# A change to a kernel

A Trainium2 kernel in Tile. Each change is traced through the code before it is run; then its result is given, and at the end why.

## The inputs

From the reference program:

~~~python
D_MODEL = 1024
BATCH = 1
SEQ = 1024
DEPTH = 1
HEAD_DIM = 64
D_ATTN = D_MODEL // 2
D_RWKV = D_MODEL - D_ATTN
N_Q_HEADS = D_ATTN // HEAD_DIM
N_KV_HEADS = max(1, N_Q_HEADS // 4)
Q_PER_KV = N_Q_HEADS // N_KV_HEADS
D_KV = N_KV_HEADS * HEAD_DIM
WINDOW = 128
BLOCK = 128
N_BUCKETS = 32
MAX_DISTANCE = 128
N_RWKV_HEADS = D_RWKV // HEAD_DIM
LORA_DECAY = 64
LORA_ICLR = 64
LORA_GATE = 128
RWKV_COLS = 3 * D_RWKV + LORA_DECAY + LORA_ICLR + LORA_GATE
RWKV_SPLITS = (D_RWKV, 2 * D_RWKV, 3 * D_RWKV, 3 * D_RWKV + LORA_DECAY, 3 * D_RWKV + LORA_DECAY + LORA_ICLR)
D_IN = D_ATTN + 2 * D_KV + RWKV_COLS
D_FF = 4 * D_MODEL
CONV_WIDTH = 3
NORM_EPS = 1e-6
GN_EPS = 64e-5
NEG_INF = -1e30
CHUNK = 64
D_MIX = D_MODEL
GLA_W = D_MIX // 2
GLA_HEADS = 4
GLA_DV = GLA_W // GLA_HEADS
GLA_DK = GLA_DV // 2
GLA_QK_W = GLA_HEADS * GLA_DK
GLA_GATE_RANK = 16
GLA_GATE_TAU = 16.0
HGRN_W = D_MIX // 4
HGRN_HEADS = 4
HGRN_DV = HGRN_W // HGRN_HEADS
HGRN_DK = 64
SB_HEADS = 4
def setup_inputs(seed=0):
    out = dict(first_inputs(seed))
    for name, value in second_inputs(seed + 1).items():
        if name != "x":
            out[name + "_2"] = value
    return out
def setup_inputs(seed=0):
    import zlib
    import numpy as np
    out = dict(_drawn_inputs(seed))
    spreads = {}
    factors = {'norm_mix_post': 3.331,
     'norm_ffn_pre': 3.561,
     'norm_ffn_post': 43.399,
     'sinks': 26.303,
     'ln_x_g': 3.662,
     'ln_x_b': 3.699,
     'conv_b': 3.426,
     'b_ada_2': 5.946,
     'w_gla_gate2_2': 3.281,
     'b_gla_gate_2': 8.0,
     'gla_norm_w_2': 72.068,
     'hgrn_norm_w_2': 96.241}
    for name, (base, spread) in spreads.items():
        noise = np.random.default_rng([zlib.crc32(name.encode()), seed]).standard_normal(out[name].shape)
        drawn = base * np.exp(spread * noise) if base else spread * noise
        out[name] = __import__('jax').numpy.asarray(drawn.astype(out[name].dtype))
    for name, factor in factors.items():
        out[name] = (out[name] * factor).astype(out[name].dtype)
    return out
~~~

## The kernel

This version passes the check below. Parts that the changes do not touch are left out, as marked.

~~~python
from contextlib import ExitStack
import concourse.bass as bass
import concourse.tile as tile
from concourse import mybir
from concourse._compat import with_exitstack
F32 = mybir.dt.float32
F32R = mybir.dt.float32r
AF = mybir.ActivationFunctionType
ALU = mybir.AluOpType
PSUM = bass.MemoryType.PSUM
DRAM = bass.MemoryType.DRAM
X = mybir.AxisListType.X
NT = 1024
D = 1024
HALF = 512
Q = 256
NFF = 32
EXP_HALF = 0.6065306597126334
AY = 1.33
RP = 0.9
LATE = 0
RG, AG, RS, AS = 1, 0, 1, 0
RF, RAT, RFF, RR, RE = 1, 1.131, 1.15, 1.5, 1
TB, MB, RH, YS1, YS2 = 3, 1, 1.5, 1.2, 1.7
YL, YT, YB, YC = 1.2, 2.5, 2.7, 3.6
HEAD, RB, G1, Y1, Y2 = [0, 2, 4, 14], 1.144, 3, 12.5, 9.309
NPRE = 16
R1, R2, R3 = 1.0, 0.7, 0.7
# ... lines 29 to 34 stand in the diff
C_ID, C_BLK, C_GT = 0, 128, 256
C_ONES2 = 384
C_SCAN = 386
C1_END = C_SCAN + 512
C_TRI, C_STRICT, C_NEG = C1_END, C1_END + 128, C1_END + 256
C_LV = C1_END + 384
C3_END = C_LV + 320
C_ANTI = C3_END
C_HOT = C_ANTI + 128
C_END = C_HOT + 383
_P = [("mix", 14), ("w0", 4), ("a0", 4), ("k_k", 4), ("k_a", 4), ("r_k", 4), ("ln_g", 4), ("ln_b", 4),
      ("sinks", 8), ("gb", 2), ("gnw", 1), ("hnw", 1), ("lb", 2), ("c", 8),
      ("cw0", 64), ("cw1", 64), ("cw2", 64), ("cb", 64)]
P_OFF = {}
_o = 0
for _n, _w in _P:
    P_OFF[_n] = (_o, _w)
    _o += _w
P_END = _o
P1_END = P_OFF["cw0"][0]
@with_exitstack
def tile_hybrid_blocks(ctx: ExitStack, tc: tile.TileContext, a: dict, out: bass.AP):
    nc = tc.nc
    V, S, G, T, SY = nc.vector, nc.scalar, nc.gpsimd, nc.tensor, nc.sync
    def pool(name, bufs, space=None, stack=ctx, side="left"):
        kw = {} if space is None else {"space": space}
        if space is not DRAM:
            kw.update(side=side, reuse_waits="tile")
        return stack.enter_context(tc.tile_pool(name=name, bufs=bufs, **kw))
    def act(out, in_, func, **kw):
        S.activation(out=out, in_=in_, func=func, **kw)
    def tt(out, in0, in1, op, eng=None):
        (eng or V).tensor_tensor(out=out, in0=in0, in1=in1, op=op)
    def stt(out, in0, scalar, in1, op0, op1):
        V.scalar_tensor_tensor(out=out, in0=in0, scalar=scalar, in1=in1, op0=op0, op1=op1)
    def ts(out, in0, s1, op0, s2=None, op1=None, eng=None):
        kw = {} if op1 is None else {"op1": op1}
        (eng or V).tensor_scalar(out=out, in0=in0, scalar1=s1, scalar2=s2, op0=op0, **kw)
    DQ = SY
    PE0, PE1 = V, V
    ADD, SUB, MUL, MAX, MIN = ALU.add, ALU.subtract, ALU.mult, ALU.max, ALU.min
    cst = pool("cst", 1)
    hp = pool("hp", 1)
    wp = pool("wp", 3)
    xp = pool("xp", 1)
    sm = pool("sm", 2)
    dr = pool("dr", 1, DRAM)
    psg = pool("psg", 2, PSUM)
    C = cst.tile([128, C1_END], F32, name="C")
    P = cst.tile([128, P1_END], F32, name="P")
    first = [xp.tile([128, D], F32, tag="xt", name="xt", bufs=2) for _ in range(2)]
    for i in range(2):
        SY.dma_start(out=first[i], in_=a["x"][i * 128:(i + 1) * 128, :])
        if i == 0:
            SY.dma_start(out=C[:, 0:128], in_=a["consts"][:, 0:128])
            gbc0 = xp.tile([128, D], F32, tag="gbc", name="gbc", bufs=1)
            SY.dma_start(out=gbc0, in_=a["norm_mix_pre"].broadcast_to([128, D]))
    def cc(off, n=128, p=128):
        return C[0:p, off:off + n]
    ident = cc(C_ID)
    def prm(name, j=0, n=1):
        o, w = P_OFF[name]
        return P[:, o + j:o + j + n]
    half_c = cst.tile([128, 16], F32, name="half_c")
    V.memset(half_c, -0.5)
    one_c = cst.tile([128, 1], F32, name="one_c")
    V.memset(one_c, 1.0)
    def rpow(dst, src):
        G.tensor_tensor(out=dst, in0=src, in1=half_c[0:src.shape[0], 0:src.shape[1]], op=ALU.pow)
# ... lines 104 to 121 stand in the diff
            for l, r in ((wl, rh), (wh, rl), (wh, rh)):
                T.matmul(out=ps, lhsT=l, rhs=r, start=(first and n == 0), stop=(last and n == 3 * len(wk) - 1))
# ... lines 124 to 133 stand in the diff
        hi = hp.tile([128, 8, HALF], F32R, tag="hi", name="hi")
        lo = hp.tile([128, 8, HALF], F32R, tag="lo", name="lo")
        return hi, lo
    def run(gen):
        for _ in gen:
            pass
    clock = [0.0]
    class Stream:
        def __init__(self, gen, rate=1.0, ahead=0):
            self.gen, self.rate, self.t, self.live, self.ahead = gen, rate, clock[0], True, ahead
        def step(self):
            if not self.ahead:
                return next(self.gen)
            with tc.high_priority(offset=self.ahead):
                return next(self.gen)
    def weave(*main, also=()):
        streams = list(main) + list(also)
        while any(s.live for s in main):
            for s in sorted((s for s in streams if s.live), key=lambda s: s.t):
                try:
                    c = s.step()
                except StopIteration:
                    s.live = False
                    break
                if c is not None:
                    clock[0] = s.t
                    s.t += c * s.rate
                    break
                s.t = max(s.t, clock[0])
            else:
                raise AssertionError("all wait")
    def bcast_load(src):
        t = xp.tile([128, D], F32, tag="gbc", name="gbc", bufs=1)
        SY.dma_start(out=t, in_=src.broadcast_to([128, D]))
        return t
    def rstd_of(xt, junk):
        ss = sm.tile([128, 1], F32, tag="ss", name="ss")
        act(junk, xt, AF.Square, accum_out=ss)
# ... lines 172 to 176 left out
    def rstd_halves(xt):
        ss = sm.tile([128, 2], F32, tag="ss2", name="ss2")
        for b in range(2):
            junk = wp.tile([128, 512], F32, tag="mk", name="junk", bufs=2)
# ... lines 181 to 187 left out
    def xt_load(src):
        t = xp.tile([128, D], F32, tag="xt", name="xt", bufs=2)
        SY.dma_start(out=t, in_=src)
# ... lines 191 to 193 left out
    def to_h(xs, i, hi, lo):
        for kk in range(2):
# ... lines 196 to 200 left out
            act(h, ps, AF.Copy)
            tt(lo[:, 4 * kk:4 * kk + 4, i * 128:(i + 1) * 128], ps, h.bitcast(F32), SUB)
    x1_d = [dr.tile([128, D], F32, name=f"x1_{i}") for i in range(8)]
    x2_d = [dr.tile([128, D], F32, name=f"x2_{i}") for i in range(8)]
    p1, p1a, pra = ExitStack(), ExitStack(), ExitStack()
    rc = pool("rc", 1, stack=p1)
    psr = pool("psr", 1, PSUM, stack=p1)
    psc = pool("psc", 1, PSUM, stack=p1)
    at = pool("at", 2, stack=p1a, side="right")
    psa = pool("psa", 2, PSUM, stack=p1a, side="right")
    rw = pool("rw", 1, stack=pra)
    def psa_t(shape):
        return psa.tile(shape, F32, tag="a", name="a_ps")
    z_d = [dr.tile([2, 128, HALF], F32, name=f"z_d{h}") for h in range(2)]
    q_d = [dr.tile([4, 128, HALF], F32, name=f"q_d{h}") for h in range(2)]
    rkv_d = [[dr.tile([4, 128, HALF], F32, name=f"rkv_d{h}_{w}") for w in range(3)] for h in range(2)]
    mix_d = [dr.tile([8, 128, HALF], F32, name=f"mix_d{h}") for h in range(2)]
# ... lines 218 to 226 left out
    V.memset(carry, 0.0)
    St = cst.tile([128, 4, 64], F32, name="St")
    V.memset(St, 0.0)
    TT = rc.tile([64, 16, 64], F32, name="TT")
    G.memset(TT, 0.0)
    rb = cst.tile([33, 8], F32, name="rb")
    V.memset(rb, NEG)
    def tables():
        SY.dma_start(out=P, in_=a["params"][:, 0:P1_END])
        SY.dma_start(out=C[:, 128:], in_=a["consts"][:, 128:C1_END])
        SY.dma_start(out=wlora, in_=a["w_lora"])
        SY.dma_start(out=wgate, in_=a["w_gate_up"])
# ... lines 239 to 241 left out
        SY.dma_start(out=rb[0:32, :], in_=a["rel_bias"])
        ctmp = xp.tile([128, 511], F32, tag="xs", name="ctmp", bufs=2)
        SY.dma_start(out=ctmp, in_=a["consts"][:, C_ANTI:C_END])
# ... lines 245 to 247 left out
        V.tensor_copy(seq, seq_ps)
        seq_d = dr.tile([8, 383], F32, name="seq_d")
        SY.dma_start(out=seq_d, in_=seq)
        for b in range(2):
# ... lines 252 to 254 left out
            for c in range(2):
                bp = psa_t([128, 2, 256])
                T.matmul(out=bp, lhsT=ctmp[:, 0:128], rhs=hk[:, 2 * c:2 * c + 2, :], start=True, stop=True)
                V.tensor_copy(bias[:, 4 * b + 2 * c:4 * b + 2 * c + 2, :], bp)
    def pre1(half, gbc):
        for i in range(4):
# ... lines 261 to 268 left out
            normed[half].append(xs)
    normed = [[], []]
    def proj1(half):
        if half == 0:
            pre1(0, gbc0)
        hi, lo = new_h()
# ... lines 275 to 279 left out
        def shifted(u, dst, ps):
# ... lines 281 to 283 left out
            if half == 0:
                V.tensor_copy(carry[:, u:u + 1], ps[:, HALF - 1:HALF])
        order = [0, 1] + list(range(8, 20)) + [2, 3, 4, 5, 6, 7]
        for n, u in enumerate(order):
            if half == 0 and n == NPRE:
                pre1(1, gbc0)
            ps = gemm_unit(a["w_in"][u], hi, lo)
# ... lines 291 to 303 left out
            elif u >= 4:
                act(ev, ps, AF.Copy, scale=0.125)
                SY.dma_start(out=q_d[half][u - 4], in_=ev)
            elif u == 2:
                act(kT[:, half * HALF:(half + 1) * HALF], ps, AF.Copy)
            else:
                act(ev, ps, AF.Copy)
# ... lines 311 to 313 left out
                V.tensor_copy(vtok[:, 4 * half:4 * half + 4, :], vp)
# ... lines 315 to 320 left out
    def after(what):
        while what not in done1:
            yield None
    def bc(ap, n):
        return ap.unsqueeze(2).to_broadcast([ap.shape[0], ap.shape[1], n])
# ... lines 326 to 330 left out
        return psr.tile(shape, F32, tag="ra", name="ra")
    def psb_r(shape):
        return psr.tile(shape, F32, tag="rb", name="rb_")
    rws = {}
    def rwkv_a(e, dbl):
# ... lines 336 to 339 left out
        def tmp(nm, shape=(128, 4, 128)):
            return rw.tile(list(shape), F32, tag="t2", name=nm, bufs=7)
        def keep(nm, shape):
            return rw.tile(shape, F32, name=nm, bufs=dbl)
        z = rw.tile([128, 2, 128], F32, name="z", bufs=1 + dbl)
        SY.dma_start(out=z, in_=z_d[half][:, :, tok].rearrange("a p t -> p a t"))
        r, k = tmp("r"), tmp("k")
        SY.dma_start(out=k, in_=rkv_d[half][1][:, :, tok].rearrange("j p t -> p j t"))
        SY.dma_start(out=r, in_=rkv_d[half][0][:, :, tok].rearrange("j p t -> p j t"))
        l_d = dr.tile([32, 32, 32], F32, tag="l_d", name="l_d", bufs=2)
        x_d = dr.tile([32, 32, 32], F32, tag="x_d", name="x_d", bufs=2)
# ... lines 351 to 363 left out
        V.tensor_tensor_scan(out=flat(E), data0=cc(C_SCAN, 512), data1=flat(sgw), initial=0.0, op0=MUL, op1=ADD)
# ... lines 365 to 369 left out
        tt(kk, k, bc(prm("k_k", 0, 4), 128), MUL, G)
# ... lines 371 to 378 left out
        V.tensor_copy(q8(sq), bc(rn, 64))
# ... lines 380 to 384 left out
        if dbl == 2 and e > 1:
            yield from after(("c", e - 2))
# ... lines 387 to 398 left out
        V.tensor_copy(EC, q8(E)[:, :, 63:64])
# ... lines 400 to 407 left out
        tt(r, r, bc(prm("r_k", 0, 4), 128), MUL, G)
# ... lines 409 to 413 left out
        for b in range(2):
# ... lines 415 to 420 left out
            for h in range(2):
                tt(MT[:, 4 * b:4 * b + 4, h, :], gps[h], cc(C_GT).unsqueeze(1).to_broadcast([128, 4, 128]), MUL)
# ... lines 423 to 428 left out
        for b in range(2):
# ... lines 430 to 432 left out
            act(UV[:, 4 * b:4 * b + 4, :], tp, AF.Copy)
# ... lines 434 to 436 left out
            act(BKt[:, 4 * b:4 * b + 4, :], tp, AF.Copy)
# ... lines 438 to 440 left out
    def rwkv_b(e, dbl):
        yield from after(("a", e))
# ... lines 443 to 448 left out
        G.memset(XT, 0.0)
        for g in range(4):
            G.memset(flat(XT[32 * g:32 * g + 32])[:, g:256:36], 1.0)
# ... lines 452 to 463 left out
        V.transpose(out=XQ[0:32], in_=TT[0:32, :, 0:32])
# ... lines 465 to 470 left out
        for b in range(2):
            act(XQ[32:64, 8 * b:8 * b + 8], qp[32 + 64 * b:64 + 64 * b], AF.Copy)
# ... lines 473 to 478 left out
        for b in range(2):
            act(TT[0:32, 8 * b:8 * b + 8, 32:64], qp[64 * b:64 * b + 32], AF.Copy)
# ... lines 481 to 485 left out
        act(AR[:, :, 1, :], ap_, AF.Copy)
# ... lines 487 to 495 left out
        for b in range(2):
            W0.append(rw.tile([64, 8, 64], F32, tag="W0" if dbl == 2 else "t3", name="W0", bufs=2))
            V.tensor_copy(W0[b], wp_[64 * b:64 * b + 64])
# ... lines 499 to 503 left out
        for b in range(2):
            act(flat(UV[0:64, 4 * b:4 * b + 4, :]), flat(yp[64 * b:64 * b + 64]), AF.Copy)
        yield 4
        done1.add(("b", e))
    def rwkv_c(e, dbl):
        yield from after(("b", e))
# ... lines 510 to 513 left out
        def tmp(nm, shape=(128, 4, 128)):
            return rw.tile(list(shape), F32, tag="t3", name=nm, bufs=2)
# ... lines 516 to 547 left out
        for h in range(2):
            V.tensor_reduce(out=mu[:, :, h], in_=ou[h][:, 0], axis=X, op=ADD)
        ts(mu, mu, 1.0 / 64, MUL)
        og, o2 = tmp("og", (128, 8, 64)), tmp("o2", (128, 8, 64))
        for h in range(2):
            tt(og[:, h:8:2, :], ou[h][:, 0], mu[:, :, h].to_broadcast([128, 4, 64]), SUB)
        act(o2, og, AF.Square)
        vr = sm.tile([128, 8, 1], F32, tag="vr", name="vr")
        V.tensor_reduce(out=vr, in_=o2, axis=X, op=ADD)
# ... lines 557 to 572 left out
        SY.dma_start(out=mix_d[half][4:8, :, tok].rearrange("a p t -> p a t"), in_=oT)
        done1.add(("c", e))
        yield 5
    def attention(qd):
        half, off = divmod(qd, 2)
        yield from need1(half, *range(2, 8))
        for b in range(2):
# ... lines 580 to 589 left out
            for w in (0, 2):
                sps = [psa_t([128, 2, 256]) for _ in range(2)]
# ... lines 592 to 595 left out
                for g in range(2):
                    st = at.tile([128, 2, 256], F32, tag="st", name="st", bufs=4)
                    for i in range(2):
                        h = 4 * g + w + i
                        V.tensor_tensor_reduce(out=st[:, i, ko:], in0=sps[g][:, i, ko:], in1=bias[:, h, ko:], scale=1.0,
                                               scalar=NEG, op0=ADD, op1=MAX, accum_out=mx[:, h:h + 1])
                    sc.append(st)
# ... lines 603 to 611 left out
            def spread(w):
# ... lines 613 to 617 left out
                if n:
                    act(pt, tp, AF.Copy)
                else:
                    act(pt[:, :, 1, :], tp[:, :, 1, :], AF.Copy)
# ... lines 622 to 643 left out
            V.reciprocal(out=rc.rearrange("p a b -> p (a b)"), in_=sums)
# ... lines 645 to 650 left out
            act(av, tp, AF.Copy)
# ... lines 652 to 654 left out
    def mix_parts(src, t0, hi, lo, ks):
        n = hi.shape[2]
        ks = list(ks)
        while ks:
# ... lines 659 to 663 left out
            m = wp.tile([128, HALF // n, n], F32, tag="mk", name="mixk", bufs=2)[:, 0:kn, :]
            SY.dma_start(out=m, in_=src[k:k + kn, :, t0:t0 + n].rearrange("a p t -> p a t"))
            split(hi[:, k:k + kn, :], lo[:, k:k + kn, :], m)
            yield 1
    def row_products(p, hi, lo, wh, wl, k, i, first, last):
        tok = slice(i * 128, i * 128 + 128)
        T.matmul(out=p, lhsT=hi[:, k, tok], rhs=wl, start=first, stop=False)
        T.matmul(out=p, lhsT=lo[:, k, tok], rhs=wh, start=False, stop=False)
        T.matmul(out=p, lhsT=hi[:, k, tok], rhs=wh, start=False, stop=last)
    def out_rows(w, src, t0, hi, lo, pst, y, ks=range(8)):
        ks = list(ks)
        yield from mix_parts(src, t0, hi, lo, ks)
        for c in range(2):
            sl = slice(512 * c, 512 * c + 512)
            ps = [pst([128, 512]) for _ in y]
            for k in ks:
                wh, wl = load_parts(w[k * 128:(k + 1) * 128, sl], [128, 512])
                for i, p in enumerate(ps):
                    row_products(p, hi, lo, wh, wl, k, i, k == ks[0], k == ks[-1])
                yield 0.65 * len(y)
            for yt, p in zip(y, ps):
                act(yt[:, sl], p, AF.Copy)
# ... lines 686 to 691 left out
        SY.dma_start(out=x1_d[t], in_=xt)
# ... lines 693 to 696 left out
    def post_weights(room):
        g_post = bcast_load(a["norm_mix_post"])
        g_ffn = [room() for _ in range(2)]
# ... lines 700 to 717 left out
    attend = Stream(attend_all(), RAT)
    weave(Stream(proj_all(), RF), Stream(stage_a(), R1, AA), Stream(stage_b(), R2, AB), Stream(stage_c(), R3, AC), also=[attend])
    pra.close()
    prb, pq = ExitStack(), ExitStack()
    rw = pool("rw2", 1, stack=prb)
    pqp = pool("pqp", 2, stack=pq)
# ... lines 724 to 729 left out
    def enter():
        yield from after(("att", 1))
        pw = post_weights(lambda: pqp.tile([128, HALF], F32, tag="gf", name="gf"))
        for i in range(0, 4, 2):
            hi, lo = (pqp.tile([128, 8, Q], F32R, name=nm, bufs=1) for nm in ("mh", "ml"))
            y = [pqp.tile([128, D], F32, tag="y", name="y") for _ in range(2)]
# ... lines 736 to 744 left out
    later = Stream(rest(), RR)
    weave(Stream(enter(), RE, AM), attend, also=[later])
# ... lines 747 to 749 left out
    fp = pool("fp", 1, stack=p2, side="right")
    psd = pool("psd", 2, PSUM, stack=p2, side="right")
    CW = fp.tile([128, 4, 64], F32, name="CW")
    SY.dma_start(out=CW, in_=a["params"][:, P1_END:P_END].rearrange("p (w u) -> p w u", w=4))
# ... lines 754 to 756 left out
        return psd.tile(shape, F32, tag="d", name="d")
# ... lines 758 to 760 left out
    def ffn(half, hi, lo):
        acc = accs[half] = fp.tile([128, 8, HALF], F32, name="acc")
        if half == 1:
            w0, w1 = (CW[:, i, :].unsqueeze(2) for i in range(2))
# ... lines 765 to 768 left out
        for g in range(8):
            hs = []
            for f in range(4 * g, 4 * g + 4):
                cv = []
                for u in (2 * f, 2 * f + 1):
                    ps = gemm_unit(a["w_up"][u], hi, lo)
# ... lines 775 to 778 left out
                    if half == 0:
                        V.tensor_copy(car[:, u, :], ps[:, HALF - 2:HALF])
                    else:
                        tt(c[:, 0:2], c[:, 0:2], dcar[:, u, :], ADD)
                    cv.append(c)
# ... lines 784 to 788 left out
                split(hh, hl, cv[0])
                hs.append((hh, hl))
            if g == 7:
                done1.add(("ups", half))
            for d in range(8):
                ps = psd_t([128, HALF])
                gemm(ps, load_w(a["w_down"][g, d]), hs)
                o = acc[:, d, :]
                if g == 0:
                    V.tensor_copy(o, ps)
# ... lines 799 to 802 left out
    def ffn_end(half):
        yield from after(("g", half, 7))
        acc = accs[half]
        g_post = bcast_load(a["norm_ffn_post"])
        for i in range(4):
            t = 4 * half + i
            tp = [psd_t([128, 4, 128]) for _ in range(2)]
# ... lines 810 to 828 left out
    def ada_vectors():
        ones = ap.tile([128, 128], F32, name="ones")
        G.memset(ones, 1.0)
        sc = sm.tile([128, 8], F32, tag="sc", name="sc")
        act(sc, prm("c", 0, 8), AF.Tanh, scale=0.5)
        stt(sc, sc, 1.0, prm("c", 0, 8), ADD, MUL)
        ts(sc, sc, 0.5, MUL)
        def total(w, m):
            bb = ap.tile([128, D], F32, name="wa", bufs=2)
            SY.dma_start(out=bb, in_=a["b_ada"][:, w * D:(w + 1) * D].broadcast_to([128, D]))
            yield YA
            for b in range(2):
                ps = psd_t([128, 512])
                sl = slice(512 * b, 512 * b + 512)
                T.matmul(out=ps, lhsT=ones, rhs=m[:, sl], start=True, stop=True)
                tt(m[:, sl], ps, bb[:, sl], ADD)
            if w == 1:
                ts(m, m, 1.0, ADD)
            SY.dma_start(out=ada_d[w], in_=m[0:1, :])
            yield YA
        for w in range(3):
            m = ap.tile([128, D], F32, name="adam")
            for k in range(8):
                wt = ap.tile([128, D], F32, name="wa", bufs=2)
                SY.dma_start(out=wt, in_=a["w_ada"][k * 128:(k + 1) * 128, w * D:(w + 1) * D])
                if k == 0:
                    ts(m, wt, sc[:, 0:1], MUL)
                else:
                    stt(m, wt, sc[:, k:k + 1], m, MUL, ADD)
                yield YA
            yield from total(w, m)
    ada_d = [dr.tile([1, D], F32, name=f"ada_d{w}") for w in range(3)]
    def pre2(t, xs, scale1, shift):
        xt = xt_load(x2_d[t])
        r = rstd_of(xt, xs)
        stt(xs, xt, r, scale1, MUL, MUL)
        tt(xs, xs, shift, ADD)
    def pre2_weights():
        shift = shp.tile([128, D], F32, name="shift")
        SY.dma_start(out=shift, in_=ada_d[0].broadcast_to([128, D]))
        return bcast_load(ada_d[1]), shift
# ... lines 870 to 876 stand in the diff
        pa.close()
        yield from after(("c", 7))
        prb.close()
        p1.close()
# ... lines 881 to 886 stand in the diff
        def room():
            return (hb.tile([128, 8, HALF], F32R, tag="hi", name="hi2"), hb.tile([128, 8, HALF], F32R, tag="lo", name="lo2"))
        py = ExitStack()
        yp = pool("yp", 1, stack=py)
        y = [yp.tile([128, D], F32, name=f"y{i}") for i in range(4)]
        hi, lo = room()
        yield from out_rows(a["w_out"], mix_d[1], 0, hi, lo, ps_x, y)
        pw = post_weights(lambda: yp.tile([128, HALF], F32, tag="gf", name="gf", bufs=2))
        h2.extend(room())
        for i in range(4):
            post_mix(4 + i, y[i], *pw)
            yield 10
        for i in range(4):
            to_h(y[i], i, *h2)
            yield 5
        done1.add("h2")
        py.close()
        yield 0.1
        yield from after(("g", 1, G1))
        w = pre2_weights()
        nxt.extend(new_h())
        py = ExitStack()
        yp = pool("yp", 1, stack=py)
        y = [yp.tile([128, D], F32, name=f"y{i}") for i in range(4)]
        for i in range(4):
            pre2(i, y[i], *w)
            yield Y1
        for i in range(4):
            to_h(y[i], i, *nxt)
            yield Y2
        py.close()
        run(proj2(0))
        for c in units(0, HEAD, ps_x):
            yield c * RB
    def ffn_all():
# ... lines 922 to 928 stand in the diff
    qk_d = [[dr.tile([2, 128, HALF], F32, name=f"qk_d{h}_{j}") for j in range(4)] for h in range(2)]
    v_d = [[dr.tile([HALF, 512 if w == 0 else 256], F32, name=f"v_d{h}_{w}") for w in range(2)] for h in range(2)]
    gate_d = [dr.tile([8, 128, HALF], F32, name=f"gate_d{h}") for h in range(2)]
    qc_d = [dr.tile([2, 128, HALF], F32, name=f"qc_d{h}") for h in range(2)]
    mix2_d = [dr.tile([8, 128, HALF], F32, name=f"mix2_d{h}") for h in range(2)]
    lra_t = {}
    done = set()
    GL, ST, HG = [0, 2, 4, 8, 9, 1, 3, 10, 11], [22, 20, 26, 23, 21, 27], [12, 14, 18, 13, 15, 19]
    ORD = [[9, 8, 1, 3, 10, 11, 16, 12, 18, 13, 15, 19, 22, 20, 26, 23, 21, 27], [0, 2, 4, 16, 22, 20, 12, 14, 9, 8, 18, 1, 3, 15, 23, 13, 26, 11, 21, 27, 10, 19]]
    def values(half, w, hi, lo, pst):
        for i0 in range(0, 4, 2):
            ps = [pst([128, 512]) for _ in range(2)]
            for k in range(8):
                wh, wl = load_parts(a["w_values"][w, k * 128:(k + 1) * 128, :], [128, 512])
                for i, p in enumerate(ps):
                    row_products(p, hi, lo, wh, wl, k, i0 + i, k == 0, k == 7)
                yield 1.3
            for i, p in enumerate(ps):
                r = slice((i0 + i) * 128, (i0 + i) * 128 + 128)
                n = 256 if w else 512
                ev = evp.tile([128, HALF], F32, tag="ev", name="ev")
                act(ev[:, 0:n], p[:, 0:n], AF.Copy)
                SY.dma_start(out=v_d[half][w][r, :], in_=ev[:, 0:n])
                if w:
                    act(Vh[:, 4 * half + i0 + i, :], p[:, 256:512], AF.Copy)
        done.update((half, u) for u in ((16, 17, 24, 25) if w else (4, 5, 6, 7)))
    h3, ready = [], []
    def prepare2():
        yield from need1_x2()
        scale1, shift = pre2_weights()
        for i in range(4):
            if i < 2:
                xs = new_xs()
                pre2(4 + i, xs, scale1, shift)
            else:
                xs = xt_load(x2_d[4 + i])
                r = rstd_halves(xs)
                stt(xs, xs, r, scale1, MUL, MUL)
                tt(xs, xs, shift, ADD)
            ready.append(xs)
            yield 1.5
    def need1_x2():
        for t in range(4, 8):
            yield from after(("x2", t))
    def proj2(half):
        if half == 0:
            hi, lo = nxt
        else:
            hi, lo = new_h()
            for i in range(4):
                with tc.high_priority(offset=AP2):
                    to_h(ready.pop(0), i, hi, lo)
                yield 1
        ps = gemm_unit(a["w_lra"], hi, lo, 16)
# ... lines 983 to 995 stand in the diff
                    hb, lb = 64 * h, 64 - 64 * h
                    kh = Ks[:, u - 22, h, half * HALF:(half + 1) * HALF]
                    act(kh[hb:hb + 64], ps[hb:hb + 64], AF.Copy)
                    tt(kh[lb:lb + 64], ps[hb:hb + 64], kh[hb:hb + 64].bitcast(F32), SUB)
                done.add((half, u))
                yield 5.2
                continue
            if 8 <= u < 14 or 18 <= u < 20 or u >= 26:
                silu(ev, ps)
            else:
                act(ev, ps, AF.Copy, scale=0.125 if u in (0, 1, 20, 21) else 1.0)
            if u < 4:
                dst = qk_d[half][u % 2][u // 2]
            elif u < 12:
                dst = gate_d[half][u - 8]
            elif u < 16:
                dst = qk_d[half][2 + u % 2][(u - 12) // 2]
            elif u < 20:
                dst = gate_d[half][4 + u - 18]
            elif u < 22:
                dst = qc_d[half][u - 20]
            else:
                dst = gate_d[half][6 + u - 26]
            SY.dma_start(out=dst, in_=ev)
            done.add((half, u))
            yield 5.2
    def need(half, *us):
        while not all((half, u) in done for u in us):
            yield None
    LAST = [2, 5, 7]
    EARLY = [k for k in range(8) if k not in LAST]
    wfin, hl_end = [], []
    y1_d = [dr.tile([128, D], F32, name=f"y1_{i}") for i in range(4)]
    def fill():
        yield from units(0, ORD[0][:NP2], psg_t)
        yield from prepare2()
        yield from units(0, ORD[0][NP2:], psg_t)
        yield from proj2(1)
        yield from units(1, ORD[1], psg_t)
        yield from need(0, *(("mix", k) for k in range(8)))
        w = finish_weights()
        wfin.extend(w)
        hi, lo = new_h()
        for i in range(0, 4, 2):
            tok = slice(i * 128, i * 128 + 256)
            y = [new_xs() for _ in range(2)]
            yield from out_rows(a["w_out_2"], mix2_d[0], i * 128, hi[:, :, tok], lo[:, :, tok], psg_t, y)
            for j, yt in enumerate(y):
                finish(i + j, yt, *w)
                yield 5
        yield from need(1, *(("mix", k) for k in EARLY))
        hi, lo = new_h()
        hl_end.extend((hi, lo))
        for i in range(0, 4, 2):
            tok = slice(i * 128, i * 128 + 256)
            y = [new_xs() for _ in range(2)]
            yield from out_rows(a["w_out_2"], mix2_d[1], i * 128, hi[:, :, tok], lo[:, :, tok], psg_t, y, EARLY)
            for j, yt in enumerate(y):
                residual(4 + i + j, yt, w[0])
# ... lines 1055 to 1061 stand in the diff
        act(dst, dst, AF.Ln, bias=one_c)
        act(dst, dst, AF.Exp, scale=-1.0)
        tt(dst, dst, ps, MUL)
    tc.keep_in_program_order(S.preload_act_table_set("natural_log_exp_and_others"))
    pb.close()
    p3 = ExitStack()
    kq = pool("kq", 1, stack=p3)
    Ks = kq.tile([128, 2, 2, NT], F32R, name="Ks")
    Vh = kq.tile([128, 8, 256], F32, name="Vh")
    filler = Stream(fill(), RP)
    weave(end, also=[filler])
    p2.close()
    gp = pool("gp", 1, stack=p3)
    sp = pool("sp", 2, stack=p3)
    pss = pool("pss", 1, PSUM, stack=p3)
    psb = pool("psb", 1, PSUM, stack=p3)
    C3 = gp.tile([128, C3_END - C1_END], F32, name="C3")
    SY.dma_start(out=C3, in_=a["consts"][:, C1_END:C3_END])
    tri_r = gp.tile([128, 128], F32R, name="tri_r")
    V.tensor_copy(tri_r, C3[:, 0:128])
    strict = C3[:, 128:256]
    rest_r = gp.tile([128, 128], F32R, name="rest_r")
    V.tensor_copy(rest_r, strict)
    negm = C3[:, 256:384]
    lvm = C3[:, 384:704].rearrange("p (l t) -> p l t", l=5)
    wg2 = gp.tile([16, 256], F32, name="wg2")
    SY.dma_start(out=wg2, in_=a["w_gla_gate2"])
    Sg = [gp.tile([128, 128 if jj < 2 else 64], F32, name=f"Sg{jj}") for jj in range(4)]
    for jj in range(4):
        V.memset(Sg[jj], 0.0)
    lbt = gp.tile([128, 2], F32, name="lbt")
    tt(lbt, prm("lb", 0, 2), prm("lb", 0, 2), SUB)
    act(lbt, lbt, AF.Exp)
    lbr = gp.tile([128, 2], F32, name="lbr")
    V.reciprocal(out=lbr, in_=lbt)
    tt(lbt, lbt, lbr, MUL)
    tt(lbt, lbt, lbt, SUB)
    oml = gp.tile([128, 2], F32, name="oml")
    ts(oml, lbt, -1.0, MUL, 1.0, ADD)
    V.reciprocal(out=lbr, in_=oml)
# ... lines 1102 to 1106 left out
        return pss.tile(shape, F32, tag="s", name="s", bufs=2)
    def pst_t(shape):
        return pss.tile(shape, F32, tag="t", name="t")
    gls = {}
    def slots(tail):
        def slot(nm, shape, use=None):
            return gp.tile(shape, F32, tag=nm + tail, name=nm, bufs={"tmp": TB, "mk": MB}.get(nm, 1))
        return slot
    rooms = {is_g: (slots("g" if is_g else "h"), pss_t, pst_t) for is_g in (True, False)}
    def gla_levels(half, jj, q, k, b, c0, c1):
        slot = rooms[jj < 2][0]
        n0, m = c0 * 64, (c1 - c0) * 64
        XL = slot("XL", [128, 6, m])
        k, b = k[:, n0:n0 + m], b[:, n0:n0 + m]
        for l in range(6):
# ... lines 1122 to 1127 left out
            tt(ar.rearrange("p (n t) -> p n t", n=n), b.rearrange("p (n t) -> p n t", n=n), ref, SUB)
# ... lines 1129 to 1134 left out
    def gla_a(half, jj):
# ... lines 1136 to 1140 left out
        def tmp(nm):
            return slot("tmp", [128, HALF], nm)
# ... lines 1143 to 1159 left out
        tt(mn, mn, e, SUB)
        if not is_g:
            j2 = jj - 2
            tt(k, mn, k, SUB)
# ... lines 1164 to 1169 left out
        V.tensor_tensor_scan(out=b, data0=cc(C_SCAN, HALF), data1=mn, initial=0.0, op0=MUL, op1=ADD)
# ... lines 1171 to 1173 left out
        kh = tmp("kh")
        tt(c8(kh), c8(b)[:, :, 63:64].to_broadcast([128, 8, 64]), c8(b), SUB)
        act(kh, kh, AF.Exp, scale=tau)
        tt(kh, kh, k, MUL)
        ebl = slot("ebl", [128, 8, 1])
        act(ebl, c8(b)[:, :, 63:64], AF.Exp, scale=tau)
        def pair_T(dst, src):
            ps = pst_t([128, 8, 64])
            for c in range(8):
                for h in range(2):
                    hb = 64 * h
                    T.matmul(out=ps[hb:hb + 64, c, :], lhsT=src[hb:hb + 64, c * 64:(c + 1) * 64],
                             rhs=C[hb:hb + 64, C_ID + hb:C_ID + hb + 64], start=True, stop=True)
            act(dst, ps, AF.Copy)
        yield YT
        k2 = slot("k2", [128, 8, 64])
        pair_T(k2, kh)
# ... lines 1191 to 1198 left out
    def gla_b(half, jj):
        q, k, b, qt, k2, V2, ebl = gls[half, jj]
        dv = 128 if jj < 2 else 64
        slot, pss_t, pst_t = rooms[jj < 2]
        PT = slot("PT", [128, 8, 64])
        Sa = slot("Sa", [128, 8, dv])
        V.tensor_copy(Sa[:, 0, 0:dv], Sg[jj])
        nb = 512 // dv
        for c in range(8):
            if c % nb == 0:
                kv = pst_t([128, nb, dv])
                for n in range(nb):
                    for h in range(2):
                        hb = 64 * h
                        T.matmul(out=kv[hb:hb + 64, n, :], lhsT=k2[hb:hb + 64, c + n, :], rhs=V2[hb:hb + 64, c + n, 0:dv],
                                 start=True, stop=True)
                yield YT
            stt(Sa[:, c + 1, 0:dv] if c < 7 else Sg[jj], Sa[:, c, 0:dv], ebl[:, c, :], kv[:, c % nb, :], MUL, ADD)
        for c in range(0, 8, 2):
            if c % 4 == 0:
                XL = gla_levels(half, jj, q, k, b, c, c + 4)
                yield YL * 4
            ps = [pss_t([128, 5, 64]) for _ in range(2)]
            four = [(x, hb, hb ^ 64 * x) for x in range(2) for hb in (0, 64)]
            def prod(l, at, lc, rc, n):
                for x, hb, ob in four:
                    if l < 6:
                        o = (c % 4 + x) * 64
                        kl, ql = XL[hb:hb + 64, l, o + lc:o + lc + n], XL[hb:hb + 64, l, o + rc:o + rc + n]
                    else:
                        o = (c + x) * 64
                        kl, ql = k[hb:hb + 64, o:o + 64], q[hb:hb + 64, o:o + 64]
                    T.matmul(out=ps[x][ob + lc:ob + lc + n, at, rc:rc + n], lhsT=kl, rhs=ql, start=True, stop=True)
            for l in (2, 3, 4, 5):
                prod(l, l - 2, 0, 0, 64)
            prod(6, 4, 0, 0, 64)
            for l, lc, rc, n in ((1, 0, 16, 16), (1, 32, 48, 16), (0, 0, 32, 32)):
                prod(l, 0, lc, rc, n)
# ... lines 1237 to 1249 stand in the diff
        qt, V2, PT, Sa = gls.pop((half, jj))
        is_g = jj < 2
        yield from need(half, *((8 + 2 * jj, 9 + 2 * jj) if is_g else (16 + jj,)))
        dv = 128 if is_g else 64
        nb = 512 // dv
        slot, pss_t, pst_t = rooms[jj < 2]
        gt = slot("gt", [128, 2 if is_g else 1, HALF])
        if is_g:
            SY.dma_start(out=gt, in_=gate_d[half][2 * jj:2 * jj + 2].rearrange("a p t -> p a t"))
        else:
            SY.dma_start(out=gt[:, 0, :], in_=gate_d[half][2 + jj])
        for c0 in range(0, 8, nb):
            po = pst_t([128, nb, dv])
            for n in range(nb):
                c = c0 + n
                for hb in (0, 64):
                    T.matmul(out=po[hb:hb + 64, n, :], lhsT=PT[hb:hb + 64, c, :], rhs=V2[hb:hb + 64, c, 0:dv], start=True, stop=False)
                for hb in (0, 64):
                    T.matmul(out=po[hb:hb + 64, n, :], lhsT=qt[hb:hb + 64, c * 64:(c + 1) * 64], rhs=Sa[hb:hb + 64, c, 0:dv],
                             start=False, stop=True)
            on = slot("tmp", [128, 8, 64], "on").rearrange("p (n x) d -> p n (x d)", n=nb)
            act(on, po, AF.Square)
            ss = sm.tile([128, nb, 1], F32, tag="ssn", name="ssn")
            V.tensor_reduce(out=ss, in_=on, axis=X, op=ADD)
            ts(ss, ss, 1.0 / dv, MUL, EPS, ADD)
            r = sm.tile([128, nb, 1], F32, tag="rsn", name="rsn")
            rpow(flat(r), flat(ss))
            tt(on, po, r.to_broadcast([128, nb, dv]), MUL)
            if is_g:
                tp = pst_t([128, 4, 2, 64])
                for n in range(4):
                    T.transpose(tp[:, n, :, :].rearrange("p h t -> p (h t)"), on[:, n, :], ident)
                for h in range(2):
                    sl = slice(c0 * 64, c0 * 64 + 256)
                    stt(gt[:, h, sl].rearrange("p (n t) -> p n t", n=4), tp[:, :, h, :], prm("gnw"),
                        gt[:, h, sl].rearrange("p (n t) -> p n t", n=4), MUL, MUL)
            else:
# ... lines 1287 to 1299 left out
    def stick(half):
        for p, qb in ((p, qb) for p in range(2) for qb in range(2)):
# ... lines 1302 to 1306 left out
            qh, ql = (sp.tile([128, 2, Q], F32R, name=nm, bufs=1) for nm in ("qh", "ql"))
            split(qh, ql, qs)
# ... lines 1309 to 1312 left out
            def scores(kb):
                off = max(kb - first, 0) * 128
                diag = kb >= first
                def tmp(nm, dt=F32):
                    return sp.tile([128, 2, Q], dt, tag=nm, name=nm)[:, :, off:]
# ... lines 1318 to 1324 left out
                act(ar, z, AF.Copy)
# ... lines 1326 to 1328 left out
                if diag:
                    tt(e[:, :, 0:128], e[:, :, 0:128], strict.unsqueeze(1).to_broadcast([128, 2, 128]), MUL)
                split(sh, sl, e)
# ... lines 1332 to 1336 left out
            def weights(kb, diag, off, ar, sh, sl, before):
# ... lines 1338 to 1341 left out
                for c0, c1 in zip(cuts, cuts[1:]):
                    sums(tri_r, c0, c1, sh, sl, off, kb == top)
                tt(ar, ar, R[:, :, off:], SUB)
                if diag:
                    tt(ar[:, :, 0:128], ar[:, :, 0:128], negm.unsqueeze(1).to_broadcast([128, 2, 128]), ADD)
                act(ar, ar, AF.Exp)
                for c0, c1 in zip(cuts, cuts[1:]):
# ... lines 1349 to 1353 left out
            held, before = None, None
            for kb in range(top, -1, -1):
                new = scores(kb)
                n = (Q - new[2]) / Q
                yield YS1 * n + .4
                if held:
                    before = weights(*held, before)
                    yield YS2 * n + 0.4
                held = new
            weights(*held, before)
            yield from need(half, 26 + p)
            gt = sp.tile([128, Q], F32, name="gtc", bufs=1)
            SY.dma_start(out=gt, in_=gate_d[half][6 + p][:, tok])
            tt(gt, po, gt, MUL)
            SY.dma_start(out=mix2_d[half][6 + p][:, tok], in_=gt)
            if qb:
                done.add((half, ("mix", 6 + p)))
    def finish_weights():
        gate = shp.tile([128, D], F32, tag="shift", name="gate")
        SY.dma_start(out=gate, in_=ada_d[2].broadcast_to([128, D]))
        return gate, bcast_load(a["final_norm"])
    def residual(t, yt, gate):
        xt = xt_load(x2_d[t])
        tt(yt, yt, gate, MUL)
        tt(yt, yt, xt, ADD)
        return xt
    def last_norm(t, yt, junk, fin):
        r = rstd_of(yt, junk)
        stt(junk, yt, r, fin, MUL, MUL)
        SY.dma_start(out=out[0, t * 128:(t + 1) * 128, :], in_=junk)
    def finish(t, yt, gate, fin):
        last_norm(t, yt, residual(t, yt, gate), fin)
    def gated(jj):
        for half in range(2):
            for j in (jj, jj + 1):
                yield from gla_a(half, j)
                yield from gla_b(half, j)
                yield from gla_c(half, j)
# ... lines 1392 to 1400 stand in the diff
    w2p = pool("w2p", 1, stack=p4)
    gate, fin = wfin
    hi, lo = hl_end
    run(mix_parts(mix2_d[1], 0, hi, lo, LAST))
    wk = {}
    for k in LAST:
        for c in range(2):
            sl = slice(512 * c, 512 * c + 512)
            wr = w2p.tile([128, 512], F32, name=f"we{k}{c}")
            SY.dma_start(out=wr, in_=a["w_out_2"][k * 128:(k + 1) * 128, sl])
            tt(wr, wr, gate[:, sl], MUL)
            wk[k, c] = [w2p.tile([128, 512], F32R, name=f"we{x}{k}{c}") for x in "hl"]
            split(*wk[k, c], wr)
    y1 = []
    for i in range(4):
        y1.append(w2p.tile([128, D], F32, name=f"ye{i}"))
        SY.dma_start(out=y1[i], in_=y1_d[i])
    for i in range(4):
        for c in range(2):
            sl = slice(512 * c, 512 * c + 512)
            p = psx.tile([128, 512], F32, tag=f"x{c}", name="xe")
            for k in LAST:
                row_products(p, hi, lo, *wk[k, c], k, i, k == LAST[0], k == LAST[-1])
            tt(y1[i][:, sl], p, y1[i][:, sl], ADD)
        last_norm(4 + i, y1[i], new_xs(), fin)
    p4.close()
def _consts():
    import numpy as np
    p = np.arange(128)[:, None]
    f = np.arange(128)[None, :]
    c = np.zeros((128, C_END), np.float32)
    c[:, C_ID:C_ID + 128] = p == f
    c[:, C_ANTI:C_ANTI + 128] = p + f == 127
    c[:, C_BLK:C_BLK + 128] = p // 64 == f // 64
    s, t = p % 64, f % 64
    c[:, C_GT:C_GT + 128] = np.where(f < 64, s <= t, s < t)
    c[:, C_TRI:C_TRI + 128] = p >= f
    c[:, C_STRICT:C_STRICT + 128] = p < f
# ... lines 1439 to 1460 left out
def _pack(inp):
# ... lines 1462 to 1474 left out
    parts = {
# ... lines 1476 to 1481 left out
    p["params"] = np.concatenate([parts[n] for n, _ in _P], axis=1)
# ... lines 1483 to 1488 left out
    p["w_in"] = units(np.concatenate(order, axis=1))
    p["w_lora"] = np.concatenate([g["w_decay_up"][0], g["w_iclr_up"][0]], axis=0)
# ... lines 1491 to 1496 left out
    w2 = g["w_in_2"][0]
    p["w_in_2"] = units(np.concatenate([w2[:, :1024], w2[:, 1040:]], axis=1))
    p["w_values"] = np.stack([w2[:, 512:1024], np.concatenate([w2[:, 2064:2320], w2[:, 3088:3344]], axis=1)])
# ... lines 1500 to 1524 left out
~~~

## The check

Each version is built for the chip and then run in the instruction-level simulator with its race detector on. The run must end, and the outputs must be finite and agree with the reference within bounds. A version can fail by a data race, a semaphore race, a deadlock, NaN or inf, wrong values, a read of memory that it has not written, or a refusal by the build. The simulator fills memory that was never written with NaN and refuses most reads of bytes that still belong to an earlier tile. Tile gives a tile its slot at its first write; tiles of one tag take their slots in the order in which the code first writes them, while other ready work may be reordered; a deadlock over slots is found when the kernel is built.

## Change 1, to the kernel above

~~~diff
--- before.py
+++ after.py
@@ -29,6 +29,7 @@
 AA, AB, AC, AM = 250, 400, 300, 0
 NP2, AP2 = 11, 250
 YA = 14
+KY = 12
 EPS = 1e-6
 GN_EPS = 64e-5
 NEG = -1e30
@@ -104,18 +105,22 @@
     def split(hi, lo, src):
         act(hi, src, AF.Copy)
         tt(lo, src, hi.bitcast(F32), SUB)
-    low_eng = [V]
     def load_parts(src, shape):
         wr = wp.tile(shape, F32, tag="wr", name="wr")
         SY.dma_start(out=wr, in_=src)
         wh = wp.tile(shape, F32R, tag="wh", name="wh")
         wl = wp.tile(shape, F32R, tag="wl", name="wl")
-        act(wh, wr, AF.Copy)
-        tt(wl, wr, wh.bitcast(F32), SUB, low_eng[0])
+        split(wh, wl, wr)
         return wh, wl
     def load_w(src, m=128):
         wh, wl = load_parts(src, [128, 4, m])
         return [(wh[:, k, :], wl[:, k, :]) for k in range(4)]
+    def load_kept(parts):
+        w = []
+        for tag, src in zip(("wh", "wl"), parts):
+            w.append(wp.tile([128, 4, 128], F32R, tag=tag, name=tag))
+            SY.dma_start(out=w[-1].bitcast(F32), in_=src)
+        return [(w[0][:, k, :], w[1][:, k, :]) for k in range(4)]
     def gemm(ps, wk, rk, first=True, last=True):
         n = 0
         for (wh, wl), (rh, rl) in zip(wk, rk):
@@ -124,10 +129,10 @@
                 n += 1
     def psg_t(shape):
         return psg.tile(shape, F32, tag="g", name="gr")
-    def gemm_unit(src, hi, lo, m=128):
+    def gemm_unit(src, hi, lo, m=128, parts=None):
         ps = psg.tile([m, hi.shape[2]], F32, tag="g", name="g")
         for b in range(2):
-            w = load_w(src[:, 4 * b:4 * b + 4, :], m)
+            w = load_kept(parts[b]) if parts else load_w(src[:, 4 * b:4 * b + 4, :], m)
             gemm(ps, w, [(hi[:, k, :], lo[:, k, :]) for k in range(4 * b, 4 * b + 4)], b == 0, b == 1)
         return ps
     def new_h():
@@ -870,7 +875,7 @@
     pb = ExitStack()
     h2, nxt = [], []
     def between():
-        nonlocal ap, shp, ps_x, evp
+        nonlocal ap, shp, ps_x, evp, kp
         pa = ExitStack()
         ap = pool("ap", 1, stack=pa)
         yield from ada_vectors()
@@ -881,6 +886,7 @@
         shp = pool("shp", 1)
         evp = pool("evp", 2)
         hb = pool("hb", 1, stack=pb)
+        kp = pool("kp", 1, stack=pb)
         psx = pool("psx", 4, PSUM, stack=pb)
         def ps_x(shape):
             return psx.tile(shape, F32, tag="x", name="x")
@@ -922,7 +928,7 @@
         yield from ffn(0, *h)
         yield from after("h2")
         yield from ffn(1, *h2)
-    ap = shp = ps_x = evp = None
+    ap = shp = ps_x = evp = kp = None
     def ends():
         for half in range(2):
             yield from ffn_end(half)
@@ -983,13 +989,28 @@
         lra_t[half] = evp.tile([16, HALF], F32, name="lra", bufs=1)
         V.tensor_copy(lra_t[half], ps)
         h3.append((hi, lo))
+    kept = {}
+    def keep_parts():
+        yield from after("h2")
+        for u in sorted(u for u in ORD[1] if u not in (4, 16)):
+            kept_u = []
+            for b in range(2):
+                wr = kp.tile([128, 4, 128], F32, name="kr")
+                SY.dma_start(out=wr, in_=a["w_in_2"][u][:, 4 * b:4 * b + 4, :])
+                parts = [kp.tile([128, 4, 128], F32R, name=nm) for nm in ("kh", "kl")]
+                split(*parts, wr)
+                kept_u.append([dr.tile([128, 4, 128], F32, name=f"kd{u}_{b}_{x}") for x in range(2)])
+                for d, t in zip(kept_u[-1], parts):
+                    SY.dma_start(out=d, in_=t.bitcast(F32))
+                yield KY
+            kept[u] = kept_u
     def units(half, order, pst):
         hi, lo = h3[half]
         for u in order:
             if u in (4, 16):
                 yield from values(half, u // 16, hi, lo, pst)
                 continue
-            ps = gemm_unit(a["w_in_2"][u], hi, lo)
+            ps = gemm_unit(a["w_in_2"][u], hi, lo, parts=kept.get(u))
             ev = evp.tile([128, HALF], F32, tag="ev", name="ev")
             if 22 <= u < 24:
                 for h in range(2):
@@ -1055,7 +1076,7 @@
                 SY.dma_start(out=y1_d[i + j], in_=yt)
                 yield 4
     end = Stream(ends())
-    weave(Stream(ffn_all(), RFF), Stream(between()), also=[later, end])
+    weave(Stream(ffn_all(), RFF), Stream(between()), Stream(keep_parts()), also=[later, end])
     def silu(dst, ps):
         ts(dst, ps, -44.0, MAX)
         act(dst, dst, AF.Exp, scale=-1.0)
@@ -1237,13 +1258,8 @@
             for x in range(2):
                 mk = slot("mk", [128, 5, 64])
                 tt(mk, ps[x], lvm, MUL)
-                tt(mk[:, 0:2], mk[:, 0:2], mk[:, 2:4], ADD, G)
-                tt(mk[:, 0], mk[:, 0], mk[:, 1], ADD, G)
-                if x == 0:
-                    tt(PT[:, c], mk[:, 0], mk[:, 4], ADD, G)
-                else:
-                    for i0, o0 in ((0, 64), (64, 0)):
-                        tt(PT[o0:o0 + 64, c + 1], mk[i0:i0 + 64, 0], mk[i0:i0 + 64, 4], ADD)
+                for i0, o0, n in (((0, 0, 128),), ((64, 0, 64), (0, 64, 64)))[x]:
+                    V.tensor_reduce(out=PT[o0:o0 + n, c + x, :].unsqueeze(2), in_=mk[i0:i0 + n].rearrange("p l t -> p t l"), axis=X, op=ADD)
             yield YB * 2
         gls[half, jj] = (qt, V2, PT, Sa)
     def gla_c(half, jj):
@@ -1392,9 +1408,7 @@
     def sticks():
         for half in range(2):
             yield from stick(half)
-    low_eng[0] = G
     weave(filler, Stream(gated(0), RG, AG), Stream(gated(2), RH, AG), Stream(sticks(), RS, AS))
-    low_eng[0] = V
     p3.close()
     p4 = ExitStack()
     psx = pool("psx2", 3, PSUM, stack=p4)
~~~

### Trace

1. Hunks, in order.
- `KY = 12` is a yield weight.
- `load_parts` drops `low_eng` and calls `split`; tags wr/wh/wl are unchanged. `load_kept` is new: two DMAs from DRAM into tags "wh" and "wl".
- `gemm_unit` takes `parts=None` and chooses between the two loaders.
- `between` adds `kp` to its `nonlocal` and opens pool `kp` (bufs 1, stack `pb`).
- `kp` joins the `= None` line.
- `kept` and `keep_parts` are new: kr/kh/kl tiles, and DRAM tiles `kd{u}_{b}_{x}`. `units` passes `parts=kept.get(u)`.
- `Stream(keep_parts())` becomes a main stream.
- In `gla_b`, the additions over `mk` become `V.tensor_reduce` into PT.
- The two `low_eng` assignments go.

2. `load_parts`. Old: `act(wh, wr, AF.Copy)`, then `tt(wl, wr, wh.bitcast(F32), SUB, low_eng[0])`. `split(wh, wl, wr)` runs the same Copy and the same subtract, always on V. The operands are SBUF, so V is legal. Does any `low_eng` use remain? The list, its one use and both assignments are all deleted in the diff, and no other printed line names it.

3. The reduction. `mk` is [128, 5, 64]. The old result was planes 0+2, plus 1+3, plus 4, which is the sum of all five. The new input `rearrange("p l t -> p t l")` is [n, 64, 5], and reducing X gives [n, 64], matching `PT[...].unsqueeze(2)` at [n, 64, 1].
   - The tuple at x=0 is `((0, 0, 128),)`: PT[0:128, c] from mk[0:128].
   - At x=1 it gives PT[0:64, c+1] from mk[64:128], then PT[64:128, c+1] from mk[0:64], the same swap as the old `((0, 64), (64, 0))`.
   - For c = 0, 2, 4, 6, columns 0..7 of PT are all written, both halves. Column 3 is c=2, x=1; column 7 is c=6, x=1.

   Only the order of fp32 additions changes, which costs rounding only.

4. Is that reduction legal? It has one SBUF input, reduces along the free dimension, is F32 in and out, and partitions come from dim 0 only. The input may start at partition 64 with the output at 0, but there is a single tensor input, so the two-quadrant hang described in the Trainium skill's VectorE page, which needs two SBUF inputs, is not in play. The removed G adds had been ordered by Tile; the new V read after the V write of `mk` is likewise tracked by Tile, and with one "mk" slot per side the next `tt(mk, ps[x], ...)` waits for the reduces' release.

5. Name binding of `kp`. `ap = shp = ps_x = evp = kp = None` stands in the enclosing function, so `nonlocal` compiles. `keep_parts` reads `kp` only after `yield from after("h2")`. In `between` the order is pool `kp`, then `room()`, `out_rows`, `to_h`, then `done1.add("h2")`. So `kp` is a pool before the first `kp.tile`.

6. Pool nesting. `kp` is opened between `hb` and `psx` on `pb`. `yp` on `py` sits above and closes before `pb`. `pb.close()` follows the weave, which runs `while any(s.live for s in main)`, and `keep_parts` is in main, so its last tile is written into an open pool. `kp` tiles may be made while the second `yp` is open; `xp` and `sm` already receive new tiles under later pools, and slot addresses are settled by the scheduler rather than at the call.

7. Space. kr, kh and kl are 4*128*4 = 2048 bytes each with bufs 1, so 6144 bytes per partition for the life of `pb`. Several tiles of `fp` stand in left-out lines, so the total cannot be formed and no refusal follows from print.

8. `keep_parts` by hand. ORD[1] has 22 distinct entries; without 4 and 16 there are 20 units, sorted 0, 1, 2, 3, 8, ... 27.
   - First trip, u=0, b=0: kr loaded from `a["w_in_2"][0][:, 0:4, :]`, `split(kh, kl, kr)`, then kh to kd0_0_0 and kl to kd0_0_1.
   - Next, b=1: kr again from columns 4:8. Its slot is free after the Copy and the subtract; kh waits for its store DMA and for the subtract that reads it.
   - Last, u=27, b=1: kd27_1_0 and kd27_1_1.

   Can this cycle? Each kr load depends only on an earlier split, each split on earlier stores, each store on its split: all edges point backward, so there is no loop over slots. DRAM names differ for all 80 tiles, so no tag is shared.

9. Consumption. `kept[u] = kept_u` is set after both halves, so `kept.get(u)` gives None or two complete pairs. `units(0, HEAD, ps_x)` may find kept[0] or kept[2] and read them early; in half 1 all are present. `load_kept(parts[b])` zips "wh" with element 0 (high) and "wl" with element 1 (low), in the order `split(*parts, wr)` filled them. It returns four pairs, as `load_w` does. Columns 4b..4b+3 match k in `range(4 * b, 4 * b + 4)`.

10. Is the DRAM read ordered after the store? Both go through SY, and the Trainium skill's DMA page says same-queue DMAs are not ordered: a reader needs the writer's completion semaphore. The kd buffers are tiles of `dr`, as `x1_d` and `mix_d` are, so Tile records the write and puts the wait on the read. That closes the race.

11. Dtype on SY. An F32R destination from an F32 source would be a cast, and the Trainium skill's DMA page ties casts to GpSimd. The code uses `w[-1].bitcast(F32)` from an F32 DRAM tile, and on the store `t.bitcast(F32)` to F32: equal dtypes, so a plain copy. Bits are kept, and they are values that ACT and V already rounded on writing F32R tiles. Would the builder object to an F32R matmul operand whose last writer is a DMA under an F32 view? Every other printed F32R operand is written as F32R (even `tri_r` goes through a V copy). No printed line enforces a writer's dtype, and the Trainium skill does not say; this remains a risk, not a finding.

12. Slots "wh" and "wl" (bufs 3) are now first-written by DMA or by ACT/V, in code order. Shapes are [128,4,128], at most the earlier 2 KiB. Each `gemm` frees its pair; in `load_kept` neither tile waits for a later one.

13. Weave. `keep_parts` yields None until "h2"; `between` and `ffn_all` progress meanwhile, so "all wait" is not reached through it. Its 40 yields of 12 may lengthen the weave and let `end` finish there. Then `weave(end, also=[filler])` returns at once, `p2.close()` follows, and `filler`, still live, is a main stream of the later weave. What `gla_a` needs from units not yet run goes through `need`, which yields None.

14. Weighing. No race, slot cycle, unwritten read or changed sum was found. The riskiest new access is the DRAM read in `load_kept` after the stores in `keep_parts`; it closes at `kept_u.append([dr.tile(...)...])`, which puts those bytes under Tile's tracking. Left over are refusals by the build, over the F32 view of F32R operands first and space second. The forecast is a pass.

Verdict before the run: it passes the check (chance of passing: 68 in 100).

### Result

The version passed the check. It also gave the right result on a Trainium2 chip.

## Why change 1 passed

A near version was refused by the build:

~~~text
ValueError: only gpsimd can initiate dmas that cast (dtypes that differ, or float32r to float32r), but attempted to cast in_=AP(tensor=Tile(name='kh_11628', shape=VecI64([128, 4, 128]), dtype=dt.float32r, base_partition=0, manual_sbuf_range=None, manual_base_name=None, donated_from=None), offset=0, ap=[[512, 128], [128, 4], [1, 128]], const_val=None, runtime_checks=(), dep_tracking_offset=None) to out=AP(tensor=Tile(name='kd0_0_0_11632', shape=VecI64([128, 4, 128]), dtype=dt.float32r, base_partition=0, manual_sbuf_range=None, manual_base_name=None, donated_from=None), offset=0, ap=[[512, 128], [128, 4], [1, 128]], const_val=None, runtime_checks=(), dep_tracking_offset=None)
[cut]
~~~

From that version to this one:

~~~diff
--- before.py
+++ after.py
@@ -120,5 +120,5 @@
         for tag, src in zip(("wh", "wl"), parts):
             w.append(wp.tile([128, 4, 128], F32R, tag=tag, name=tag))
-            SY.dma_start(out=w[-1], in_=src)
+            SY.dma_start(out=w[-1].bitcast(F32), in_=src)
         return [(w[0][:, k, :], w[1][:, k, :]) for k in range(4)]
     def gemm(ps, wk, rk, first=True, last=True):
@@ -1000,7 +1000,7 @@
                 parts = [kp.tile([128, 4, 128], F32R, name=nm) for nm in ("kh", "kl")]
                 split(*parts, wr)
-                kept_u.append([dr.tile([128, 4, 128], F32R, name=f"kd{u}_{b}_{x}") for x in range(2)])
+                kept_u.append([dr.tile([128, 4, 128], F32, name=f"kd{u}_{b}_{x}") for x in range(2)])
                 for d, t in zip(kept_u[-1], parts):
-                    SY.dma_start(out=d, in_=t)
+                    SY.dma_start(out=d, in_=t.bitcast(F32))
                 yield KY
             kept[u] = kept_u
~~~

The easiest break is the dtype of the new round trip. `keep_parts` stores the F32R tiles kh and kl to DRAM, and `load_kept` brings them back into F32R tiles "wh" and "wl", all issued from `SY`. This version holds because the kd tiles are F32 and both ends use `bitcast(F32)`: `SY.dma_start(out=d, in_=t.bitcast(F32))` and `SY.dma_start(out=w[-1].bitcast(F32), in_=src)`. Each DMA is F32 to F32, so the bits pass unchanged.

The near version had F32R kd tiles and no bitcast. The build stopped at the store from kh to kd0_0_0, though both sides are float32r. The rule comes from the message: "dtypes that differ, or float32r to float32r" is a cast, and only gpsimd may start one. The DMA page agrees: a float32r source is read as float32, so a float32r destination always casts. The unbitcast load in `load_kept` would likely be refused too (not run).

The store-to-load order in DRAM rests on Tile tracking the `dr.tile` buffers. The `V.tensor_reduce` sums the same five planes of `mk` into the same halves of PT as the removed adds.

The trace in hindsight. Step 11 decided the case: it compared the dtypes on `SY` and found a plain copy at both ends. It named the F32-source cast but not the float32r-to-float32r case that the message adds. Step 14 ranked the DRAM ordering as riskiest, while the near version broke on dtype.

The recounts hold: 22 entries less two give 20 units, 40 trips and 80 kd tiles; 3 × 2048 is 6144 bytes.

The result settles two open doubts: the build accepts the F32R matmul operands that `load_kept` writes by DMA from the `dr` tiles through an F32 view (step 11), and the pools fit (step 7, which rested on left-out lines). Step 10's ordering claim rests on Tile's dependency tracking; the race detector reported nothing.

To carry over. When F32R tiles are saved to DRAM and reloaded by DMAs from the sync queue, check that both ends of each DMA are F32, by a bitcast view if needed, because float32r to float32r also counts as a cast that only gpsimd may start.
